# A change to a kernel

A Trainium2 kernel in raw Bass. Each change is traced through the code before it is run; then its result is given, and at the end why.

## The inputs

From the reference program:

~~~python
D_MODEL = 1024
BATCH = 1
SEQ = 256
DEPTH = 2
MEM_LEN = 256
HEAD_DIM = 128
A_HEADS = 8
B_HEADS = 8
A_WIDTH = A_HEADS * HEAD_DIM
B_WIDTH = B_HEADS * HEAD_DIM
EVEN_WIDTH = A_WIDTH + B_WIDTH
EVEN_IN = 3 * A_WIDTH + 3 * B_WIDTH + EVEN_WIDTH
C_WIDTH = D_MODEL
C_BLOCKS = 8
C_BLOCK_DIM = C_WIDTH // C_BLOCKS
CONV_WIDTH = 4
RG_C = 8.0
D_HEADS = 8
D_WIDTH = D_HEADS * HEAD_DIM
ODD_WIDTH = C_WIDTH + D_WIDTH
ODD_IN = C_WIDTH + 3 * D_WIDTH + ODD_WIDTH
HGRN_CHUNK = 32
RET_CHUNK = 64
MOBA_BLOCK = 256
MOBA_TOPK = 3
MOBA_QCHUNK = 16
ROPE_THETA = 500000.0
ROPE_DIM = HEAD_DIM // 4
RET_THETA = 10000.0
XA_HEADS = 4
XA_HEAD_DIM = 128
XA_WIDTH = XA_HEADS * XA_HEAD_DIM
N_EVEN = (DEPTH + 1) // 2
N_ODD = DEPTH // 2
EPS = 1e-6
kernel_name = 'hybrid_hgrn2_moba_rglru_retention'
~~~

The reference program's inputs, by name, type and shape:

~~~text
x: float32 [1, 256, 1024]
mem: float32 [1, 256, 1024]
positions: int32 [1, 256]
hgrn_lb_logits: float32 [3, 1024]
ev_norm: float32 [1, 1024]
ev_w_in: float32 [1, 1024, 8192]
ev_hgrn_gain: float32 [1, 1024]
ev_w_out: float32 [1, 2048, 1024]
od_norm: float32 [1, 1024]
od_w_in: float32 [1, 1024, 6144]
od_conv_w: float32 [1, 4, 1024]
od_conv_b: float32 [1, 1024]
od_rg_wa: float32 [1, 8, 128, 128]
od_rg_ba: float32 [1, 1024]
od_rg_wx: float32 [1, 8, 128, 128]
od_rg_bx: float32 [1, 1024]
od_rg_lambda: float32 [1, 1024]
od_ret_gain: float32 [1, 1024]
od_ret_bias: float32 [1, 1024]
od_w_out: float32 [1, 2048, 1024]
xa_norm: float32 [2, 1024]
xa_mem_norm: float32 [2, 1024]
xa_wq: float32 [2, 1024, 512]
xa_wkv: float32 [2, 1024, 1024]
xa_wo: float32 [2, 512, 1024]
final_norm: float32 [1024]
~~~

## The kernel

This version passes the check below. Parts that the changes do not touch are left out, as marked.

~~~python
from contextlib import ExitStack
import numpy as np
import concourse.bass as bass
from concourse import mybir
F32 = mybir.dt.float32
F32R = mybir.dt.float32r
I32 = mybir.dt.int32
ALU = mybir.AluOpType
ACT = mybir.ActivationFunctionType
AX_X = mybir.AxisListType.X
P = 128
S = 256
D = 1024
KC = D // P
T = S // P
# ... lines 16 to 36 left out
SLABS = []
for _g in range(2):
    SLABS += [("A", "f", "F", _g), ("A", "i", "T", _g), ("A", "q", "F", _g), ("A", "z", "F", _g)]
for _g in range(2):
    SLABS += [("B", "q", "F", _g), ("B", "k", "F", _g), ("B", "v", "T", _g), ("B", "z", "F", _g)]
SLABS += [("OUT0", (0, 0), "T", 0), ("OUT0", (0, 1), "T", 0), ("OUT0", (1, 0), "T", 0), ("OUT0", (1, 1), "T", 0)]
SLABS += [("XA0", "k", "F", 0), ("XA0", "q", "F", 0), ("XA0", "v", "T", 0), ("XA0", "o", "W", 0), ("XA1", "k", "F", 0)]
for _g in range(2):
    SLABS += [("C", "x", "F", _g), ("C", "z", "F", _g)]
for _g in range(2):
    SLABS += [("D", "q", "F", _g), ("D", "k", "F", _g), ("D", "v", "T", _g), ("D", "z", "F", _g)]
SLABS += [("OUT1", (0, 0), "T", 0), ("OUT1", (0, 1), "T", 0), ("OUT1", (1, 0), "T", 0), ("OUT1", (1, 1), "T", 0)]
SLABS += [("XA1", "v", "T", 0), ("XA1", "q", "F", 0), ("XA1", "o", "W", 0)]
NSLAB = len(SLABS)
def slab(stage, part, g=0):
    return [n for n, s in enumerate(SLABS) if s[0] == stage and s[1] == part and s[3] == g][0]
TURN = {}
_t = 0
for _n, (_stage, _part, _kind, _g) in enumerate(SLABS):
    if _stage[:3] == "OUT" and _part[0] == 1:
        TURN[_n] = TURN[_n - 2]
# ... lines 58 to 63 stand in the diff
            return ctx.enter_context(nc.sbuf_tensor(name, shape, dt))
        def sem(name):
            return ctx.enter_context(nc.semaphore(name))
# ... lines 67 to 69 left out
        xT_hi = sb("xT_hi", [P, KC, S], F32R)
        xT_lo = sb("xT_lo", [P, KC, S], F32R)
        y_hi = sb("y_hi", [P, 2 * KC, S], F32R)
        y_lo = sb("y_lo", [P, 2 * KC, S], F32R)
        x_sb = sb("x_residual", [P, T, D])
        memT = sb("memT", [P, KC, S])
        W = sb("work", [P, 6, 1024])
        v_sb = sb("v_rows", [P, T, 512])
# ... lines 78 to 84 left out
        ident = sb("ident", [P, P])
# ... lines 86 to 99 left out
        st = sb("stats", [P, 64])
        def wview(i, n=1):
            return W[:, i:i + n, :].rearrange("p a b -> p (a b)")
        mem_rows = shared[:, :].rearrange("p (t d) -> p t d", t=T)
# ... lines 104 to 107 left out
        fgain = wview(1)
        kx = scan_mask[:, :].rearrange("p (h t) -> p h t", h=4)
        proj = [ctx.enter_context(nc.psum_tensor(f"proj{i}", [P, 512], F32)) for i in range(4)]
        head = [ctx.enter_context(nc.psum_tensor(f"head{i}", [P, 512], F32)) for i in range(4)]
        first_landed = [sem(f"first_landed{q}") for q in range(4)]
        w_landed = [sem(f"w_landed{i}") for i in range(2)]
# ... lines 114 to 119 stand in the diff
        mem_landed = sem("mem_landed")
        gain_landed = sem("gain_landed")
# ... lines 122 to 124 left out
        fgain_landed = sem("fgain_landed")
        out_landed = sem("out_landed")
# ... lines 127 to 140 left out
        row_normed = sem("row_normed")
        sumsq = sem("sumsq")
        inv_ready = sem("inv_ready")
        rstd_ready = sem("rstd_ready")
        normed = sem("normed")
        turned = sem("turned")
        memT_ready = sem("memT_ready")
        xT_hi_ready = sem("xT_hi_ready")
        xT_lo_ready = sem("xT_lo_ready")
        mn_hi_ready = sem("mn_hi_ready")
        mn_lo_ready = sem("mn_lo_ready")
        x_added = sem("x_added")
# ... lines 153 to 197 left out
        last_sumsq = sem("last_sumsq")
        last_root = sem("last_root")
# ... lines 200 to 205 stand in the diff
            return W[:, i, :].rearrange("p (h r c) -> p h r c", h=4, r=4)
        def param(name, k):
            c = PARAM_AT[name] + k
            return prm[:, c:c + 1]
        def dram_slab(n):
            stage, part, kind, g = SLABS[n]
# ... lines 212 to 230 left out
        def raw_quarter(n, q):
            kind = SLABS[n][2]
            r = raw[:, n % 2, :]
            if kind == "F":
                return r.rearrange("p (k c) -> p k c", k=KC)[:, :, P * q:P * q + P]
            if kind == "T":
# ... lines 237 to 239 left out
        def ring_quarter(ring, n, q):
            return ring[:, q, :].rearrange("p (k c) -> p k c", k=KC if SLABS[n][2] == "F" else 2)
        def bank(n, u, half=0):
            return proj[2 * ((TURN[n] + half) % 2) + u]
        def free_of(n, u, half=0):
# ... lines 245 to 255 stand in the diff
            return blocks(2)
        block = ctx.enter_context(nc.Block())
        @block.sync
        def _(sp):
            for t in range(T):
                sp.dma_start(x_sb[:, t, :], I["x"][0][P * t:P * t + P, :]).then_inc(x_landed[t], 16)
            def first_quarter(q):
                sp.dma_start(raw_quarter(0, q), dram_slab(0)[:, :, P * q:P * q + P]).then_inc(first_landed[q], 16)
            for q in range(4):
                first_quarter(q)
            for n in range(1, NSLAB):
                if n == 2:
                    sp.dma_start(const[:], I["shape_constants"]).then_inc(pos_landed, 16)
                    sp.dma_start(memT[:, 0, :].bitcast(I32), I["positions"].broadcast_to([P, S])).then_inc(pos_landed, 16)
                if n >= 2:
                    sp.wait_ge(lo_ready, 4 * (n - 1))
                if n == slab("B", "z", 0):
                    sp.dma_start(mem_rows, I["mem"][0].rearrange("(t p) d -> p t d", p=P)).then_inc(mem_landed, 16)
                if n == slab("C", "x", 0):
                    for m, name in enumerate(("od_rg_wa", "od_rg_wx")):
                        for g in range(2):
                            sp.dma_start(rg_w[:, 2 * g + m], I[name][0][4 * g:4 * g + 4].rearrange(
                                "h i j -> i h j")).then_inc(rg_landed[g], 16)
                sp.dma_start(raw[:, n % 2, :].rearrange("p (k c) -> p k c", k=4 if SLABS[n][2] == "W" else KC),
                             dram_slab(n)).then_inc(w_landed[n % 2], 16)
# ... lines 281 to 292 stand in the diff
            pool.memset(ident[:], 0.0)
            pool.drain()
            pool.affine_select(out=ident[:], in_=ident[:], compare_op=ALU.not_equal, fill=1.0, base=0,
# ... lines 296 to 298 left out
            for name, rows in PARAM_ROWS[1:]:
                src = I[name]
                src = (src.rearrange("(k p) -> k p", p=P) if len(src.shape) == 1 else
                       src.rearrange("a (k p) -> (a k) p", p=P) if len(src.shape) == 2 else
                       src.rearrange("a b (k p) -> (a b k) p", p=P))
                r = PARAM_AT[name]
                t = r // P
                pool.dma_start(prm_rows[r - P * t:r - P * t + rows, t, :], src).then_inc(prm_landed, 16)
# ... lines 307 to 360 left out
            rg_products(0)
            y_low(4)
# ... lines 363 to 368 stand in the diff
                n, q = divmod(4 * n + q + 3, 4)
                if n >= NSLAB:
                    return
                if n == 0:
                    act.wait_ge(first_landed[q], 16)
                elif q == 0:
                    act.wait_ge(w_landed[n % 2], 16 * ((n + 1) // 2))
                if n >= 1:
                    act.wait_ge(quarter_used, 4 * (n - 1) + q + 1)
                act.activation(ring_quarter(w_hi, n, q), raw_quarter(n, q), ACT.Copy).then_inc(hi_ready, 1)
            def square_half(i, src, c):
                if i > 1 and c == 0:
                    act.wait_ge(inv_ready, i - 1)
                for t in range(T):
                    act.drain()
                    last = act.activation(junk[:, 0:512], src[:, t, 512 * c:512 * c + 512], ACT.Square,
                                          accum_out=st[:, 2 * c + t:2 * c + t + 1])
                last.then_inc(sumsq, 1)
            def root(i):
                act.wait_ge(inv_ready, i)
# ... lines 389 to 397 stand in the diff
                    act.activation(y_hi[:, k, :], memT[:, k, :], ACT.Copy,
                                   scale=param("xa_mem_norm", KC * layer + k)).then_inc(mn_hi_ready, 1)
            def silu(n):
                i = {"A": 0, "B": 2, "C": 4, "D": 6}[SLABS[n][0]] + SLABS[n][3]
# ... lines 402 to 409 left out
            def copy_bank(n, u, dst, s):
                filled(act, n, u)
                act.activation(dst, bank(n, u)[:], ACT.Copy).then_inc(s, 1)
                act.drain().then_inc(free_of(n, u), 1)
            def v_rows(n):
                for t in range(T):
                    copy_bank(n, t, v_sb[:, t, :], v_ready)
            def y_high(i):
                G = i % 4
                act.wait_ge(y_ready, i + 1)
                act.activation(y_hi[:, 4 * G:4 * G + 4, :], y_src(i), ACT.Copy).then_inc(y_hi_ready, 1)
            def row_factor(t):
# ... lines 422 to 425 left out
                act.activation(st[:, 4 + t:5 + t], st[:, t:t + 1], ACT.Sqrt, scale=1.0 / D,
                               bias=st[:, 60:61]).then_inc(row_root, 1)
# ... lines 428 to 434 left out
            act.activation(prm[:, 0:KC], proj[2][:, 0:KC], ACT.Copy).then_inc(prm_ready, 1)
# ... lines 436 to 443 left out
            act.activation(prm[:, KC:], proj[2][:, KC:N_ROWS], ACT.Copy).then_inc(prm_ready, 1)
# ... lines 445 to 448 left out
            def squares_a(g):
                for u in range(2):
                    act.wait_ge(o_psum, 2 * g + u + 1)
                    act.activation(W[:, 5, 512 * u:512 * u + 512], head[u][:], ACT.Square).then_inc(o_square, 1)
# ... lines 453 to 458 left out
            def forget_gate(f, g, u):
                filled(act, f, u)
                act.activation(W[:, 0, 512 * u:512 * u + 512], bank(f, u)[:], ACT.Sigmoid).then_inc(f_sig, 1)
# ... lines 462 to 500 left out
            def softmax_exp(i, h, moba):
                act.wait_ge(row_max, i)
                for t in range(T):
# ... lines 504 to 508 left out
                    src = pr if moba else head[h][:, 256 * t:256 * t + 256]
                    act.activation(pr, src, ACT.Exp, bias=st[:, 24 + c:25 + c], scale=SCALE,
                                   accum_out=st[:, 32 + c:33 + c]).then_inc(probs, 1)
            def turn_rows_packed(n, u, w, s):
                filled(act, n, u)
                if w == 0 and u == 0:
                    act.wait_ge(k_ready, SLABS[n][3])
# ... lines 516 to 518 left out
                copy_bank(n, u, W[:, w, 512 * u:512 * u + 512], s)
            def stage_b(g):
                q, k, v, z = (slab("B", c, g) for c in "qkvz")
                ahead(q, 0)
                silu(slab("A", "z", 1) if g == 0 else slab("B", "z", 0))
# ... lines 524 to 534 left out
                    rstd_a(1)
                else:
# ... lines 537 to 547 stand in the diff
                ahead(v, 0)
# ... lines 549 to 560 stand in the diff
                ahead(z, 1)
                softmax_exp(8 * g + 4, 1, True)
# ... lines 563 to 566 left out
            def turned_probs(i, h, cols):
                act.wait_ge(probs_turned, i)
                act.activation(wview(4, 2)[:, cols * h:cols * h + cols], head[h][:, 0:cols], ACT.Copy
                               ).then_inc(probsT_ready, 1)
            def cross_high(layer, u):
                act.wait_ge(o_psum, 8 + 2 * layer + (4 if layer else 0) + u + 1)
                act.activation(y_hi[:, KC + 2 * u:KC + 2 * u + 2, :], head[u][:].rearrange("p (h t) -> p h t", h=2),
                               ACT.Copy).then_inc(y_hi_ready, 1)
            def query(nq, h):
                act.wait_ge(quarter_used, 4 * nq + h + 1)
                act.activation(blocks(0)[:, h, :], bank(nq, h % 2, h // 2)[:, 0:S], ACT.Copy).then_inc(q_rows, 1)
                act.drain().then_inc(free_of(nq, h % 2, h // 2), 1)
            def first_cross():
                nk, nq, nv, no = (slab("XA0", c) for c in "kqvo")
# ... lines 581 to 609 left out
            def last_cross():
                nv, nq, no = (slab("XA1", c) for c in "vqo")
# ... lines 612 to 637 left out
            def norm_high(i):
                act.preload_act_table(ACT.Sqrt)
                act.wait_ge(x_added, 4 * (i - 1))
                square_half(i, x_sb, 1)
                root(i)
            def out_stage(name, layer, i):
# ... lines 644 to 667 left out
                act.wait_ge(x_added, 4 * (i - 1) - 2)
# ... lines 669 to 671 left out
            def wo_stage(no, i):
                for q in range(4):
# ... lines 674 to 676 left out
                    if q == 3:
                        act.wait_ge(x_added, 4 * (i - 1) - 2)
# ... lines 679 to 721 left out
            def root_c(g):
                act.wait_ge(one_minus, g + 1)
                act.activation(wview(3), wview(3), ACT.Sqrt).then_inc(root_ready, 1)
            def stage_c(g):
                cx, z = slab("C", "x", g), slab("C", "z", g)
                cxp = wview(0, 2)[:, 0:4 * (S + 3)].rearrange("p (h t) -> p h t", h=4)
                def rows(u):
# ... lines 729 to 731 left out
                    act.activation(cxp[:, 2 * u:2 * u + 2, 3:S + 3], bank(cx, u)[:].rearrange("p (h t) -> p h t", h=2),
                                   ACT.Copy).then_inc(cx_ready, 1)
# ... lines 734 to 763 left out
            def dm(g, h):
# ... lines 765 to 767 left out
                act.activation(dmask[:, h, :], dist[:], ACT.Exp, scale=const[:, C_LOG_G + i:C_LOG_G + i + 1],
                               bias=st[:, 61:62]).then_inc(dmask_ready, 1)
# ... lines 770 to 775 left out
            def stage_d(g):
# ... lines 777 to 825 left out
                for u in range(2):
                    act.wait_ge(o_psum, 10 + 2 * g + u + 1)
                    act.activation(W[:, 5, 512 * u:512 * u + 512], head[u][:], ACT.Square).then_inc(o_square, 1)
# ... lines 829 to 835 left out
            act.preload_act_table(ACT.Sqrt)
            def last_square(t, c):
                act.wait_ge(x_added, 12 + 2 * t + c + 1)
                act.drain()
                act.activation(junk[:, 0:512], x_sb[:, t, 512 * c:512 * c + 512], ACT.Square,
                               accum_out=st[:, 2 * c + t:2 * c + t + 1]).then_inc(last_sumsq, 1)
            def root_of_tile(t):
                act.wait_ge(first_half_ms, t + 1)
                act.drain()
                act.activation(st[:, 6 + t:7 + t], st[:, 2 + t:3 + t], ACT.Sqrt, scale=1.0 / D,
                               bias=st[:, 4 + t:5 + t]).then_inc(last_root, 1)
            def scaled(t, c):
                act.wait_ge(last_rstd, t + 1)
                act.activation(x_sb[:, t, 512 * c:512 * c + 512], W[:, 2 + t, 512 * c:512 * c + 512], ACT.Copy,
                               scale=st[:, 8 + t:9 + t]).then_inc(fin_act, 1)
            last_square(0, 0)
# ... lines 852 to 862 stand in the diff
            def ahead(n, q):
                n, q = divmod(4 * n + q + 3, 4)
                if n >= NSLAB:
                    return
# ... lines 867 to 882 stand in the diff
                                                 st[:, 6 + t:7 + t], None, ALU.mult)
# ... lines 884 to 891 stand in the diff
                for k in ks:
                    dve.wait_ge(mn_hi_ready, KC * use + k + 1)
                    dve.scalar_tensor_tensor(out=y_lo[:, k, :], in0=memT[:, k, :],
                                             scalar=param("xa_mem_norm", KC * layer + k),
                                             in1=y_hi[:, k, :].bitcast(F32),
                                             op0=ALU.mult, op1=ALU.subtract).then_inc(mn_lo_ready, 1)
            def add_turn(n, c, half=0):
                for t in range(T):
                    filled(dve, n, t, half)
                    dve.tensor_tensor(x_sb[:, t, 512 * c:512 * c + 512], bank(n, t, half)[:],
                                      x_sb[:, t, 512 * c:512 * c + 512], ALU.add).then_inc(x_added, 1)
                dve.drain().then_inc(free_of(n, 0, half), 1)
                dve.nop().then_inc(free_of(n, 1, half), 1)
            dve.memset(st[:, 60:61], EPS)
            dve.memset(st[:, 61:62], float(np.log(SCALE)))
# ... lines 907 to 914 left out
            for t in range(T):
# ... lines 916 to 918 left out
                for c in range(2):
                    dve.tensor_scalar(mem_rows[:, t, 512 * c:512 * c + 512], x_sb[:, t, 512 * c:512 * c + 512],
                                      st[:, 6 + t:7 + t], None, ALU.mult).then_inc(row_normed, 1)
# ... lines 922 to 1021 left out
            def stage_a(g):
# ... lines 1023 to 1079 left out
                for h in range(4):
                    dve.wait_ge(att_psum, 4 * g + h + 1)
                    dve.copy_predicated(att[:, h, :], seen[:], head[h][:, 0:3 * P]).then_inc(att_ready, 1)
# ... lines 1083 to 1124 left out
            def gated_b(g):
                dve.wait_ge(z_ready, 2 * (3 + g))
                for u in range(2):
                    dve.wait_ge(o_psum, 4 + 2 * g + u + 1)
                    last = dve.tensor_tensor(W[:, 3, 512 * u:512 * u + 512], head[u][:],
                                             zs[:, 2 * u:2 * u + 2, :].rearrange("p h t -> p (h t)"), ALU.mult)
                last.then_inc(y_ready, 1)
            def stage_b(g):
                q, k, v, z = (slab("B", c, g) for c in "qkvz")
# ... lines 1134 to 1138 left out
                    gated_b(0)
                ahead(k, 0)
# ... lines 1141 to 1149 stand in the diff
                ahead(v, 2)
                ahead(v, 3)
# ... lines 1152 to 1173 left out
            def first_cross():
                nk, nq, nv, no = (slab("XA0", c) for c in "kqvo")
# ... lines 1176 to 1199 left out
            def last_cross():
                nv, nq, no = (slab("XA1", c) for c in "vqo")
# ... lines 1202 to 1311 left out
            def rope_full(n, u, w, done, i):
                dve.wait_ge(halves_swapped, i)
                src = bank(n, u)[:].rearrange("p (h t) -> p h t", h=2)
                dst = blocks(w)[:, 2 * u:2 * u + 2, :]
# ... lines 1316 to 1319 left out
                dve.tensor_tensor(dst, dst, tmp, ALU.add).then_inc(done, 1)
# ... lines 1321 to 1335 left out
            def decayed(g, hs):
                for h in hs:
# ... lines 1338 to 1340 left out
                    dve.tensor_tensor(att[:, h, :], head[h][:, 0:384], dmask[:, h, :], ALU.mult).then_inc(att_ready, 1)
            def centred_rows(n, t):
                filled(dve, n, t)
                src = bank(n, t)[:].rearrange("p (h d) -> p h d", h=4)
                dve.tensor_reduce(v_sum[:, t, :, 0], src, AX_X, ALU.add)
                dve.drain()
                dve.scalar_tensor_tensor(out=v_sb[:, t, :].rearrange("p (h d) -> p h d", h=4),
                                         in0=v_sum[:, t, :, :].broadcast_to([P, 4, P]), scalar=-1.0 / P, in1=src,
                                         op0=ALU.mult, op1=ALU.add).then_inc(v_ready, 1)
                dve.drain().then_inc(free_of(n, t), 1)
            def stage_d(g):
                q, k, v, z = (slab("D", c, g) for c in "qkvz")
# ... lines 1353 to 1355 left out
                    gated_d(0)
                ahead(q, 2)
# ... lines 1358 to 1365 stand in the diff
                if g == 0:
                    one_minus_a2(1)
# ... lines 1368 to 1380 left out
                ahead(z, 3)
            def add_last(t, c):
# ... lines 1383 to 1390 stand in the diff
                dve.tensor_scalar(st[:, 4 + t:5 + t], st[:, t:t + 1], 1.0 / D, EPS, ALU.mult, ALU.add
                                  ).then_inc(first_half_ms, 1)
            def factor(t):
                dve.wait_ge(last_root, t + 1)
                dve.reciprocal(st[:, 8 + t:9 + t], st[:, 6 + t:7 + t]).then_inc(last_rstd, 1)
            def scaled(t, c):
                dve.drain()
                dve.tensor_scalar(x_sb[:, t, 512 * c:512 * c + 512], W[:, 2 + t, 512 * c:512 * c + 512],
                                  st[:, 8 + t:9 + t], None, ALU.mult).then_inc(fin_ready, 1)
            stage_c(0)
            stage_c(1)
            stage_d(0)
# ... lines 1403 to 1416 stand in the diff
        @block.tensor
        def _(pe):
# ... lines 1419 to 1425 left out
            def quarter_f(n, q, x_hi=xT_hi, x_lo=xT_lo, norm=None, four_banks=False, ks=range(KC)):
                if four_banks:
                    u, half, col = q % 2, q // 2, 0
                    if ks[0] == 0:
# ... lines 1430 to 1435 left out
                dst = bank(n, u, half)[:, col:col + S]
                wh, wl = ring_quarter(w_hi, n, q), ring_quarter(w_lo, n, q)
                for k in ks:
                    if norm is not None:
                        pe.wait_ge(xT_lo_ready, KC * norm + k + 1)
                    pe.matmul(dst, wh[:, k, :], x_hi[:, k, :], start=(k == 0), stop=False)
                    pe.matmul(dst, wh[:, k, :], x_lo[:, k, :], start=False, stop=False)
                    last = pe.matmul(dst, wl[:, k, :], x_hi[:, k, :], start=False, stop=(k == KC - 1))
                if ks[-1] == KC - 1:
                    last.then_inc(quarter_used, 1)
            def quarter_t(n, q, x_hi, x_lo, k0, half=0, start=True, stop=True):
                first = start and (q % 2 == 0 if SLABS[n][2] == "W" else q == 0)
                final = stop and (q % 2 == 1 if SLABS[n][2] == "W" else q == 3)
                if first:
                    for t in range(T):
# ... lines 1451 to 1453 left out
                for t in range(T):
                    dst = bank(n, t, half)[:]
                    tok = slice(P * t, P * t + P)
                    for k in range(2):
# ... lines 1458 to 1463 stand in the diff
                if pair == 0:
# ... lines 1465 to 1467 left out
                dst = bank(n, t, half)[:]
                tok = slice(P * t, P * t + P)
                for k in range(2):
                    kc = KC + 2 * pair + k
                    pe.matmul(dst, y_hi[:, kc, tok], wh[:, k, :], start=(pair == 0 and k == 0), stop=False)
                    pe.matmul(dst, y_lo[:, kc, tok], wh[:, k, :], start=False, stop=False)
                    last = pe.matmul(dst, y_hi[:, kc, tok], wl[:, k, :], start=False, stop=(pair == 1 and k == 1))
                if pair:
                    last.then_inc(last_filled, 1)
            def slab_f(n, qs=range(4), x=(xT_hi, xT_lo), norm=None):
                for q in qs:
                    quarter_f(n, q, x[0], x[1], norm=norm if q == 0 else None)
# ... lines 1480 to 1494 stand in the diff
            pe.wait_ge(masks_ready, 1)
            warm_up(6)
# ... lines 1497 to 1508 stand in the diff
                pe.wait_ge(hi_ready, 1)
                dst = bank(n, 0)[:, 0:S]
                wh, wl = ring_quarter(w_hi, n, 0), ring_quarter(w_lo, n, 0)
                for k in range(KC):
                    pe.wait_ge(xT_lo_ready, k + 1)
                    pe.matmul(dst, wh[:, k, :], xT_hi[:, k, :], start=(k == 0), stop=False)
                    pe.matmul(dst, wh[:, k, :], xT_lo[:, k, :], start=False, stop=False)
                pe.wait_ge(first_lo, 1)
                for k in range(KC):
# ... lines 1518 to 1524 stand in the diff
                pe.wait_ge(prm_landed, 16 * (len(PARAM_ROWS) - 1))
                pe.transpose(proj[2][:, 0:P], prm_rows[:, 0, :], ident[:])
                pe.transpose(proj[2][:, P:N_ROWS], prm_rows[0:N_ROWS - P, 1, :], ident[0:N_ROWS - P, 0:N_ROWS - P]
                             ).then_inc(prm_turned, 1)
                slab_f(n, [2, 3])
# ... lines 1530 to 1536 left out
            def mean_square_a(g):
                for u in range(2):
                    pe.wait_ge(o_square, 2 * g + u + 1)
                    pe.matmul(head[2 + u][:], avg[:], W[:, 5, 512 * u:512 * u + 512], start=True, stop=True
# ... lines 1541 to 1578 left out
            def values_out(h, spans):
                dst = head[h // 2][:, S * (h % 2):S * (h % 2) + S]
# ... lines 1581 to 1599 left out
            def stage_b(g):
                q, k, v, z = (slab("B", c, g) for c in "qkvz")
                if g == 0:
                    slab_f(q, [0])
                    mean_square_a(1)
                    slab_f(q, [1, 2, 3])
                    slab_f(k)
                    slab_t(v)
                else:
                    slab_f(q, [0, 1])
                    turn_probs_b(0)
                    slab_f(q, [2])
# ... lines 1612 to 1621 stand in the diff
                pe.wait_ge(q_ready, g + 1)
                pe.wait_ge(k_ready, g + 1)
                pe.wait_ge(y_ready, 2 + g)
                for h in range(4):
                    pe.matmul(head[h][:, 0:P], W[:, 0, S * h:S * h + P], W[:, 1, S * h:S * h + P],
                              start=True, stop=True)
                    pe.matmul(head[h][:, P:3 * P], W[:, 0, S * h + P:S * h + S], W[:, 1, S * h:S * h + S],
                              start=True, stop=True).then_inc(scores, 1)
                slab_f(z, [1, 2, 3])
            def out_proj(name, layer):
                n = slab(name, (0, 0))
                done = 4 if layer == 0 else 10
                pe.wait_ge(y_lo_ready, done - 2)
                slab_t(n, [0], x=(y_hi, y_lo), stop=False)
                if layer:
                    mean_square_d(1)
                slab_t(n, [1], x=(y_hi, y_lo), stop=False)
# ... lines 1639 to 1648 left out
            def score(h, layer):
# ... lines 1650 to 1652 left out
                for t in range(T):
                    last = pe.matmul(head[h][:, S * t:S * t + S], W[:, 0, S * h + P * t:S * h + P * t + P],
                                     kx[:, h, :], start=True, stop=True)
                last.then_inc(scores, 1)
            def turn_probs(h, layer):
                pe.wait_ge(probs_norm, 8 + 4 * layer + h + 1)
                for t in range(T):
                    for kt in range(T):
                        last = pe.transpose(head[h][:, S * kt + P * t:S * kt + P * t + P],
                                            wview(2, 2)[:, 512 * h + S * t + P * kt:512 * h + S * t + P * kt + P],
                                            ident[:])
# ... lines 1664 to 1668 left out
                if h % 2:
                    last.then_inc(o_psum, 1)
# ... lines 1671 to 1678 stand in the diff
                        score(q - 1, 0)
                slab_t(nv, [0], x=(y_hi, y_lo))
                score(3, 0)
                slab_t(nv, [1, 2], x=(y_hi, y_lo))
                for h in range(2):
                    turn_probs(h, 0)
                slab_t(nv, [3], x=(y_hi, y_lo))
# ... lines 1686 to 1690 left out
                for q in range(4):
                    if q < 2:
                        pe.wait_ge(y_lo_ready, 5 + q)
                    quarter_t(no, q, y_hi, y_lo, KC + 2 * (q % 2), half=q // 2)
# ... lines 1695 to 1702 stand in the diff
                query(1)
                score(0, 1)
# ... lines 1705 to 1729 left out
                for t in range(T):
# ... lines 1731 to 1734 left out
            stage_b(0)
            stage_b(1)
# ... lines 1737 to 1744 stand in the diff
                    for h in range(4):
                        if m == 0 and h % 2 == 0:
                            pe.wait_ge(xf_ready, 2 * g + h // 2 + 1)
                        last = pe.matmul(head[2 * m + h // 2][:, S * (h % 2):S * (h % 2) + S], rg_w[:, 2 * g + m, h, :],
# ... lines 1749 to 1751 left out
            def stage_c(g):
                cx, z = slab("C", "x", g), slab("C", "z", g)
                slab_f(cx, norm=2 if g == 0 else None)
                slab_f(z)
# ... lines 1756 to 1824 left out
~~~

## The check

Each version is built for the chip and then run in the instruction-level simulator with its race detector on. The run must end, and the outputs must be finite and agree with the reference within bounds. A version can fail by a data race, a semaphore race, a deadlock, NaN or inf, wrong values, a read of memory that it has not written, or a refusal by the build. The simulator fills memory that was never written with NaN and refuses most reads of bytes that still belong to an earlier tile.

## Change 1, to the kernel above

~~~diff
--- before.py
+++ after.py
@@ -58,6 +58,8 @@
     else:
         TURN[_n] = _t
         _t += 2 if _kind == "W" or (_stage[:2] == "XA" and _part == "q") else 1
+ROW_SLABS = [n for n, (_stage, _part, _kind, _g) in enumerate(SLABS)
+             if _kind == "T" and not (_stage[:3] == "OUT" and _part[0] == 0)]
 def hybrid_trunk(nc, I, out):
     with ExitStack() as ctx:
         def sb(name, shape, dt=F32):
@@ -114,6 +116,7 @@
         hi_ready = sem("hi_ready")
         lo_ready = sem("lo_ready")
         quarter_used = sem("quarter_used")
+        first_tile_filled = sem("first_tile_filled")
         bank_free = [sem(f"bank_free{i}") for i in range(4)]
         x_landed = [sem(f"x_landed{t}") for t in range(T)]
         a_squared = sem("a_squared")
@@ -200,6 +203,8 @@
         last_rstd = sem("last_rstd")
         fin_ready = sem("fin_ready")
         fin_act = sem("fin_act")
+        fin_pool = sem("fin_pool")
+        first_tile_gained = sem("first_tile_gained")
         def blocks(i):
             return W[:, i, :].rearrange("p (h t) -> p h t", h=4)
         def pairs(i):
@@ -245,11 +250,16 @@
             return bank_free[2 * ((TURN[n] + half) % 2) + u]
         def filled(eng, n, u, half=0):
             kind = SLABS[n][2]
+            if kind == "T" and u == 0:
+                eng.wait_ge(first_tile_filled, ROW_SLABS.index(n) + 1)
+                return
             eng.wait_ge(quarter_used, 4 * n + (2 * u + 2 if kind == "F" else 2 * half + 2 if kind == "W" else 4))
         def y_src(i):
             if i == 5:
                 return late_row.rearrange("p (h t) -> p h t", h=4)
             return blocks((4, 4, 3, 3, 2, None, 2, 2)[i])
+        def turned_at(k):
+            return head[k % 4][:, S * (k // 4):S * (k // 4) + S]
         def conv_out(g):
             if g:
                 return v_sb[:, :, :].rearrange("p t c -> p (t c)").rearrange("p (h t) -> p h t", h=4)
@@ -281,12 +291,12 @@
             sp.wait_ge(turned, 4 * 5)
             sp.dma_start(fgain, I["final_norm"].rearrange("(a d) -> a d", a=1).broadcast_to([P, D])
                          ).then_inc(fgain_landed, 16)
-            sp.wait_ge(fin_act, 1)
-            sp.dma_start(out[0][0:P, 0:512], x_sb[:, 0, 0:512]).then_inc(out_landed, 16)
             sp.wait_ge(fin_ready, 1)
             sp.dma_start(out[0][0:P, 512:1024], x_sb[:, 0, 512:1024]).then_inc(out_landed, 16)
             sp.wait_ge(fin_ready, 2)
             sp.dma_start(out[0][P:S, 0:512], x_sb[:, 1, 0:512]).then_inc(out_landed, 16)
+            sp.wait_ge(fin_pool, 1)
+            sp.dma_start(out[0][0:P, 0:512], x_sb[:, 0, 0:512]).then_inc(out_landed, 16)
             sp.wait_ge(out_landed, 16 * 4)
         @block.gpsimd
         def _(pool):
@@ -363,6 +373,16 @@
             rg_products(1)
             for i in range(5, 8):
                 y_low(i)
+            def first_tile_gain(c):
+                pool.wait_ge(x_added, 12 + c + 1)
+                pool.tensor_tensor(W[:, 2, 512 * c:512 * c + 512], x_sb[:, 0, 512 * c:512 * c + 512],
+                                   fgain[:, 512 * c:512 * c + 512], ALU.mult).then_inc(first_tile_gained, 1)
+            pool.wait_ge(fgain_landed, 16)
+            first_tile_gain(0)
+            first_tile_gain(1)
+            pool.wait_ge(last_rstd, 1)
+            pool.drain()
+            pool.tensor_scalar(x_sb[:, 0, 0:512], W[:, 2, 0:512], st[:, 8:9], None, ALU.mult).then_inc(fin_pool, 1)
         @block.scalar
         def _(act):
             def ahead(n, q):
@@ -389,9 +409,11 @@
                 act.activation(st[:, 6:8], st[:, 4:6], ACT.Sqrt).then_inc(rstd_ready, 1)
             def xT_high(i, j0, gain, gk):
                 for k in range(KC):
-                    if k % 2 == 0:
-                        act.wait_ge(turned, j0 + k // 2 + 1)
-                    act.activation(xT_hi[:, k, :], head[k // 2][:, S * (k % 2):S * (k % 2) + S], ACT.Copy,
+                    if k < 4:
+                        act.wait_ge(turned, j0 + k + 1)
+                    else:
+                        act.wait_ge(xT_lo_ready, KC * i + k - 3)
+                    act.activation(xT_hi[:, k, :], turned_at(k), ACT.Copy,
                                    scale=param(gain, gk + k)).then_inc(xT_hi_ready, 1)
             def mn_high(layer):
                 for k in range(KC):
@@ -537,11 +559,11 @@
                     act.wait_ge(mem_landed, 16)
                     square_half(1, mem_rows, 0)
                     square_half(1, mem_rows, 1)
+                    act.preload_act_table(ACT.Sqrt)
                 ahead(k, 2)
+                if g:
+                    root(1)
                 turn_rows_packed(k, 0, 1, k_rows)
-                if g:
-                    act.preload_act_table(ACT.Sqrt)
-                    root(1)
                 ahead(k, 3)
                 if g == 0:
                     y_high(1)
@@ -549,12 +571,12 @@
                 turn_rows_packed(k, 1, 1, k_rows)
                 ahead(v, 1)
                 ahead(v, 2)
+                ahead(v, 3)
                 if g:
                     for j in range(4):
                         act.wait_ge(turned, 4 + j + 1)
-                        act.activation(memT[:, 2 * j:2 * j + 2, :], head[j][:].rearrange("p (k t) -> p k t", k=2),
+                        act.activation(memT[:, j:KC:4, :], head[j][:].rearrange("p (k t) -> p k t", k=2),
                                        ACT.Copy).then_inc(memT_ready, 1)
-                ahead(v, 3)
                 ahead(z, 0)
                 v_rows(v)
                 softmax_exp(8 * g + 2, 0, True)
@@ -852,11 +874,10 @@
             last_square(0, 1)
             root_of_tile(0)
             last_square(1, 0)
-            scaled(0, 0)
             last_square(1, 1)
             root_of_tile(1)
             scaled(1, 1)
-            act.wait_ge(fin_act, 2)
+            act.wait_ge(fin_act, 1)
             act.dma_start(out[0][P:S, 512:1024], x_sb[:, 1, 512:1024]).then_inc(out_landed, 16)
         @block.vector
         def _(dve):
@@ -867,16 +888,20 @@
                 dve.wait_ge(hi_ready, 4 * n + q + 1)
                 dve.tensor_tensor(ring_quarter(w_lo, n, q), raw_quarter(n, q),
                                   ring_quarter(w_hi, n, q).bitcast(F32), ALU.subtract).then_inc(lo_ready, 1)
-            def rstd(i):
+            def rstd(i, wait=True):
                 dve.wait_ge(sumsq, 2 * (i + 1))
                 dve.tensor_tensor(st[:, 4:6], st[:, 0:2], st[:, 2:4], ALU.add)
                 dve.drain()
                 dve.tensor_scalar(st[:, 4:6], st[:, 4:6], 1.0 / D, EPS, ALU.mult, ALU.add)
                 dve.drain()
                 dve.reciprocal(st[:, 4:6], st[:, 4:6]).then_inc(inv_ready, 1)
-                dve.wait_ge(rstd_ready, i + 1)
-            def norm_rows(i, src, dst):
-                rstd(i - 1)
+                if wait:
+                    dve.wait_ge(rstd_ready, i + 1)
+            def norm_rows(i, src, dst, factor=True):
+                if factor:
+                    rstd(i - 1)
+                else:
+                    dve.wait_ge(rstd_ready, i)
                 for c in range(2):
                     for t in range(T):
                         last = dve.tensor_scalar(dst[:, t, 512 * c:512 * c + 512], src[:, t, 512 * c:512 * c + 512],
@@ -884,8 +909,8 @@
                     last.then_inc(normed, 1)
             def xT_low(i, gain, gk):
                 for k in range(KC):
-                    dve.wait_ge(xT_hi_ready, KC * i + k - k % 2 + 2)
-                    dve.scalar_tensor_tensor(out=xT_lo[:, k, :], in0=head[k // 2][:, S * (k % 2):S * (k % 2) + S],
+                    dve.wait_ge(xT_hi_ready, KC * i + k + 1)
+                    dve.scalar_tensor_tensor(out=xT_lo[:, k, :], in0=turned_at(k),
                                              scalar=param(gain, gk + k), in1=xT_hi[:, k, :].bitcast(F32),
                                              op0=ALU.mult, op1=ALU.subtract).then_inc(xT_lo_ready, 1)
             def mn_low(layer, use, ks):
@@ -1141,9 +1166,11 @@
                 ahead(k, 1)
                 if g == 0:
                     gated_a(1)
+                if g:
+                    rstd(0, wait=False)
                 ahead(k, 2)
                 if g:
-                    norm_rows(1, mem_rows, mem_rows)
+                    norm_rows(1, mem_rows, mem_rows, factor=False)
                 rope_moba(0, q_rows, q_ready, 2 * g + 2, k, 3)
                 ahead(v, 0)
                 rope_moba(1, k_rows, k_ready, 2 * g + 2, v, 1)
@@ -1358,8 +1385,8 @@
                 rope_full(q, 0, 0, q_ready, 4 * g + 1)
                 ahead(q, 3)
                 ahead(k, 0)
+                ahead(k, 1)
                 rope_full(q, 1, 0, q_ready, 4 * g + 2)
-                ahead(k, 1)
                 ahead(k, 2)
                 rope_full(k, 0, 1, k_ready, 4 * g + 3)
                 ahead(k, 3)
@@ -1383,8 +1410,9 @@
                 dve.wait_ge(last_filled, 2 * t + c + 1)
                 dve.tensor_tensor(x_sb[:, t, 512 * c:512 * c + 512], bank(NSLAB - 1, t, c)[:],
                                   x_sb[:, t, 512 * c:512 * c + 512], ALU.add).then_inc(x_added, 1)
-                dve.drain()
-                dve.tensor_tensor(W[:, 2 + t, 512 * c:512 * c + 512], x_sb[:, t, 512 * c:512 * c + 512],
+            def last_gain(c):
+                dve.drain()
+                dve.tensor_tensor(W[:, 3, 512 * c:512 * c + 512], x_sb[:, 1, 512 * c:512 * c + 512],
                                   fgain[:, 512 * c:512 * c + 512], ALU.mult)
             def mean_of_first_half(t):
                 dve.wait_ge(last_sumsq, 2 * t + 1)
@@ -1403,14 +1431,17 @@
             stage_d(1)
             out_stage("OUT1", 1, 2)
             last_cross()
-            dve.wait_ge(fgain_landed, 16)
             add_last(0, 0)
             mean_of_first_half(0)
             add_last(0, 1)
             add_last(1, 0)
-            mean_of_first_half(1)
+            dve.wait_ge(fgain_landed, 16)
+            last_gain(0)
             factor(0)
             add_last(1, 1)
+            mean_of_first_half(1)
+            last_gain(1)
+            dve.wait_ge(first_tile_gained, 2)
             scaled(0, 1)
             factor(1)
             scaled(1, 0)
@@ -1458,6 +1489,8 @@
                         pe.matmul(dst, x_hi[:, k0 + k, tok], wh[:, k, :], start=first and k == 0, stop=False)
                         pe.matmul(dst, x_lo[:, k0 + k, tok], wh[:, k, :], start=False, stop=False)
                         last = pe.matmul(dst, x_hi[:, k0 + k, tok], wl[:, k, :], start=False, stop=final and k == 1)
+                    if t == 0 and final and SLABS[n][2] == "T":
+                        last.then_inc(first_tile_filled, 1)
                 last.then_inc(quarter_used, 1)
             def last_products(q, t):
                 n, pair, half = NSLAB - 1, q // 2, q % 2
@@ -1480,15 +1513,13 @@
             def slab_t(n, qs=range(4), x=(xT_hi, xT_lo), k0=0, start=True, stop=True):
                 for q in qs:
                     quarter_t(n, q, x[0], x[1], k0 + 2 * q, start=start, stop=stop)
-            def turn_rows(src, norm, ks=range(KC)):
-                for k in ks:
-                    if k % 4 == 0:
-                        pe.wait_ge(normed, 2 * norm + k // 4 - 1)
-                    for t in range(T):
-                        last = pe.transpose(head[k // 2][:, S * (k % 2) + P * t:S * (k % 2) + P * t + P],
-                                            src[:, t, P * k:P * k + P], ident[:])
-                    if k % 2:
-                        last.then_inc(turned, 1)
+            def turn_rows(src, norm):
+                pe.wait_ge(normed, 2 * norm)
+                for b in range(4):
+                    for k in (b, b + 4):
+                        for t in range(T):
+                            last = pe.transpose(turned_at(k)[:, P * t:P * t + P], src[:, t, P * k:P * k + P], ident[:])
+                    last.then_inc(turned, 1)
             def warm_up(n):
                 for _ in range(n):
                     pe.matmul(proj[3][:, 0:P], ident[:], ident[:], start=True, stop=True)
@@ -1497,12 +1528,12 @@
             pe.wait_ge(gain_landed, 16)
             pe.transpose(proj[2][:, 0:KC], prm_rows[0:KC, 0, :], ident[0:KC, 0:KC]).then_inc(prm_turned, 1)
             for t in range(T):
-                for k in range(KC):
-                    if k % 4 == 0:
-                        pe.wait_ge(row_normed, 2 * t + k // 4 + 1)
-                    last = pe.transpose(head[k // 2][:, S * (k % 2) + P * t:S * (k % 2) + P * t + P],
-                                        mem_rows[:, t, P * k:P * k + P], ident[:])
-                    if t and k % 2:
+                warm_up(3 if t else 5)
+                pe.wait_ge(row_normed, 2 * t + 2)
+                for b in range(4):
+                    for k in (b, b + 4):
+                        last = pe.transpose(turned_at(k)[:, P * t:P * t + P], mem_rows[:, t, P * k:P * k + P], ident[:])
+                    if t:
                         last.then_inc(turned, 1)
             def first_quarter_products(n):
                 take_bank(n, 0)
@@ -1518,7 +1549,6 @@
                     last = pe.matmul(dst, wl[:, k, :], xT_hi[:, k, :], start=False, stop=(k == KC - 1))
                 last.then_inc(quarter_used, 1)
             def first_slab(n):
-                warm_up(10)
                 first_quarter_products(n)
                 slab_f(n, [1])
                 pe.wait_ge(prm_ready, 1)
@@ -1612,10 +1642,10 @@
                     out_b(0)
                     slab_f(q, [3])
                     slab_f(k)
-                    slab_t(v, [0])
+                    slab_t(v, [0, 1])
                     pe.wait_ge(y_ready, 3)
                     turn_rows(mem_rows, 1)
-                    slab_t(v, [1, 2, 3])
+                    slab_t(v, [2, 3])
                 slab_f(z, [0])
                 if g:
                     pe.wait_ge(memT_ready, 4)
@@ -1671,8 +1701,9 @@
             def first_cross():
                 nk, nq, nv, no = (slab("XA0", c) for c in "kqvo")
                 pe.wait_ge(mn_lo_ready, KC)
-                slab_f(nk, x=(y_hi, y_lo))
+                slab_f(nk, [0, 1, 2], x=(y_hi, y_lo))
                 turn_rows(W[:, 0:2, :], 2)
+                slab_f(nk, [3], x=(y_hi, y_lo))
                 for q in range(4):
                     quarter_f(nq, q, norm=1 if q == 0 else None, four_banks=True)
                     if q >= 1:
@@ -1695,8 +1726,9 @@
             def last_cross():
                 nv, nq = (slab("XA1", c) for c in "vq")
                 pe.wait_ge(mn_lo_ready, KC * 3)
-                slab_t(nv, x=(y_hi, y_lo))
+                slab_t(nv, [0, 1, 2], x=(y_hi, y_lo))
                 turn_rows(W[:, 0:2, :], 4)
+                slab_t(nv, [3], x=(y_hi, y_lo))
                 def query(q, ks=range(KC)):
                     quarter_f(nq, q, norm=3 if q == 0 else None, four_banks=True, ks=ks)
                 query(0)
@@ -1737,8 +1769,9 @@
             out_proj("OUT0", 0)
             first_cross()
             pe.wait_ge(mn_lo_ready, 2 * KC)
-            slab_f(slab("XA1", "k"), x=(y_hi, y_lo))
+            slab_f(slab("XA1", "k"), [0, 1, 2], x=(y_hi, y_lo))
             turn_rows(W[:, 0:2, :], 3)
+            slab_f(slab("XA1", "k"), [3], x=(y_hi, y_lo))
             def gates(g):
                 pe.wait_ge(rg_landed[g], 32)
                 for m in range(2):
~~~

### Trace

1. Hunks in order.
 - `ROW_SLABS` lists kind-T slabs except OUT with `_part[0] == 0`.
 - New semaphores are `first_tile_filled`, `fin_pool` and `first_tile_gained`.
 - `filled` gets an early exit for kind T, u = 0. `turned_at(k)` maps chunk k to `head[k % 4]`, half k//4.
 - SP moves the (0,0) output DMA behind `fin_pool`.
 - Pool gains two products into `W[:, 2]` and a scale into `x_sb[:, 0, 0:512]`.
 - `xT_high` and `xT_low` have new waits. In stage B, `root(1)` moves up, `memT[:, j:KC:4]` is written, and `ahead(v, 3)` moves up.
 - The ACT tail loses `scaled(0, 0)`, and its wait becomes `fin_act` 1.
 - DVE splits `rstd` from `norm_rows`, moves `ahead(k, 1)` in stage D, and splits `last_gain` from `add_last`.
 - PE increments the new semaphore, rewrites `turn_rows` and the start-up turns, moves the warm-ups, and shifts three turns before a slab's quarter 3.

2. Do the indices of `first_tile_filled` match? The list starts A i 0, A i 1, B v 0, B v 1, then OUT0 (1,0) and (1,1), XA0 v, and so on. PE increments under `t == 0 and final and SLABS[n][2] == "T"`, with `final = stop and q == 3`. The printed OUT (0,0) calls have `stop=False`, so they do not increment, matching the exclusion. A string part cannot equal 0, and the test is guarded by OUT anyway. `add_turn` must receive a (1,c) slab to see a complete sum; its call is left out. Each complete T slab gives one increment from one engine. XA `o` is kind W and keeps the old wait.

3. Can a reader of the u = 0 bank collide with PE? In quarter 3 PE finishes both k for t = 0, increments on that matmul, then writes `bank(n, 1)`, another bank. A later slab takes bank 0 only after its `bank_free`. The Trainium skill says matmuls complete in program order, so the increment covers all earlier partial sums. `last` is rebound at t = 1, so `quarter_used` stays on a different instruction.

4. Are the turned chunks where readers expect them? For b = 0, PE writes k = 0 at columns 0:256 and k = 4 at 256:512 of head[0], then increments. For b = 3 it writes k = 3 and 7. ACT's k = 0 waits j0+1, and k = 3 waits j0+4. The memT copy of head[j] goes to chunks j and j+4: for j = 1, `1:8:4` gives 1 and 5. Shapes are [P, 2, 256] on both sides.

5. Do ACT and DVE meet in a head bank? DVE's k waits `xT_hi_ready` at KC*i+k+1, so ACT's k is done; ACT may then be at k+1 to k+3, in other banks. ACT's k = 4 (bank 0) waits `xT_lo_ready` at KC*i+1, so DVE's k = 0 is done. ACT's k = 7 waits KC*i+4. DVE's k = 4 follows ACT's k = 4. No ACT-DVE overlap in one bank follows. PE moves to bank b+1 before signalled bank b matters.

6. Does that handshake deadlock? ACT at k = 4 needs DVE to start `xT_low` without needing anything ACT does later. Inside the two functions the order is hi 0, lo 0, hi 4, lo 4, acyclic. What precedes `xT_low` in each stage is left out, so that remains a residual risk.

7. Start-up: `row_normed` rises once per (t, c), so 2t+2 means both halves of tile t. `turned` rises only at t = 1, four times, as before. Warm-ups write proj[3], while the gain transpose sits in proj[2] and the first products use proj[0]. `ident` is ready by `masks_ready`.

8. Is `turn_rows` waiting for the right count? norm = 1 waits 2; norm = 4 waits 8. Two increments per `norm_rows` give exactly those. The total of `turned` is 20, and SP's `4 * 5` wait before overwriting W[:, 1] with fgain still covers the last read.

9. Stage B, g = 1. ACT squares, preloads, does `ahead(k, 2)`, then `root(1)` waits `inv_ready` 1. DVE does `ahead(k, 1)`, waits `sumsq` 2, inverts, then does `ahead(k, 2)`. ACT's `ahead(k, 2)` produces (v,1) and waits `quarter_used` 4k+2, which PE reaches in `slab_f(k)`. `norm_rows(..., factor=False)` waits `rstd_ready` 1. No cycle.

10. The moved `ahead(v, 3)` on ACT produces (z,2) and waits 4v+3, which is v quarter 2. PE reaches it after `turn_rows(mem_rows, 1)`, needing `y_ready` 3 and `normed` 2. Both come from DVE code before its later needs; neither needs memT. PE's v quarters 0 and 1 need (v,1), made by `ahead(k, 2)` on both engines ahead of `norm_rows`. Quarters 2 and 3 come from `ahead(k, 3)` and `ahead(v, 0)`. PE waits `memT_ready` 4 only after z quarter 0, whose hi part is already issued. It closes.

11. Turns before quarter 3 in XA0 k, XA1 k and XA1 v: a cycle needs DVE or ACT to demand quarter 3 before `normed`, either by `filled` at u = 1 or by `ahead(next, 0)`. `ahead(nk, 3)` makes the next slab's quarter 2 and asks only for quarter 2 used, which is satisfied. The exact placement is in lines left out. In XA0 k, the y_hi chunks read late by quarter 3 are next replaced by a later `mn_high` whose guard is also left out.

12. Stage D: DVE's `ahead(k, 1)` needs (v,0), hence ACT after k quarter 0. The k slab uses the other bank pair from q, so q's second rope is not needed for it. ACT's order there is left out.

13. Tail, DVE: add(0,0), mean 0, add(0,1), add(1,0), gain 0, factor 0, add(1,1), mean 1, gain 1. ACT: squares (0,0) and (0,1), root 0, squares (1,0) and (1,1), root 1. Square (1,0) is the third `last_sumsq`, and mean 1 waits 3. Factor 0 waits root 0, which needs only x_added 14 and mean 0. Root 1 waits mean 1. Acyclic.

14. Tail, Pool: the gains wait `x_added` 13 and 14 plus fgain. Earlier PE reads of W[:, 2] precede the last products in PE order, which `x_added` implies. The scale waits `last_rstd` 1 after `root_of_tile(0)`, so ACT's reads of x_sb tile 0 are over; `pool.drain()` covers W[:, 2] on its own lanes. All operands are SBUF, legal for Pool. DVE's `scaled(0, 1)` reads W[:, 2, 512:1024] after `first_tile_gained` 2.

15. Does ACT's `scaled(1, 1)` see W[:, 3, 512:1024]? `last_gain(1)` is followed by the drain in `scaled(0, 1)`, then `factor(1)` raises `last_rstd` to 2. Covered. fgain is awaited before `last_gain(0)`. Outputs: three SP DMAs and one on ACT make 64; `fin_ready` 1 and 2 keep their order; `fin_act` now peaks at 1, as awaited.

16. Weighing: no printed line produces a fault. The riskiest new access is ACT's read of the upper half of a head bank that DVE reads too, closed by `act.wait_ge(xT_lo_ready, KC * i + k - 3)`. Doubt lies in a deadlock through unseen orders around the cross stages and stage D. The forecast is a pass.

Verdict before the run: it passes the check (chance of passing: 83 in 100).

### Result

The version passed the check. It also gave the right result on a Trainium2 chip.

## Why change 1 passed

A near version failed with a data race:

~~~text
PsumBankConflict: PSUM bank conflict (core 0): DVE READ(head0) and the earlier Activation READ(head0) both use PSUM bank 4, partitions 0-31, and nothing orders them: the earlier instruction is Activation instruction #9 and engine DVE is only synchronized with Activation instructions through #8.
Prior Instruction I-277 : ACT Activation out=[dt.float32r@xT_hi_set+256:[[2048, 128], [1, 256]]] in=[dt.float32@head0_set+256:[[512, 128], [1, 256]], 0, dt.float32@prm_set+1:[[160, 128], [1, 1]], 0] func=ActivationFunctionType.Copy  update:S[xT_hi_ready]++1
[cut]
~~~

From that version to this one (the hunks that bear on the fault; 3 others are left out):

~~~diff
--- before.py
+++ after.py
@@ -259,4 +259,6 @@
                 return late_row.rearrange("p (h t) -> p h t", h=4)
             return blocks((4, 4, 3, 3, 2, None, 2, 2)[i])
+        def turned_at(k):
+            return head[k % 4][:, S * (k // 4):S * (k // 4) + S]
         def conv_out(g):
             if g:
@@ -408,7 +410,9 @@
             def xT_high(i, j0, gain, gk):
                 for k in range(KC):
-                    if k % 2 == 0:
-                        act.wait_ge(turned, j0 + k // 2 + 1)
-                    act.activation(xT_hi[:, k, :], head[k // 2][:, S * (k % 2):S * (k % 2) + S], ACT.Copy,
+                    if k < 4:
+                        act.wait_ge(turned, j0 + k + 1)
+                    else:
+                        act.wait_ge(xT_lo_ready, KC * i + k - 3)
+                    act.activation(xT_hi[:, k, :], turned_at(k), ACT.Copy,
                                    scale=param(gain, gk + k)).then_inc(xT_hi_ready, 1)
             def mn_high(layer):
@@ -906,6 +910,6 @@
             def xT_low(i, gain, gk):
                 for k in range(KC):
-                    dve.wait_ge(xT_hi_ready, KC * i + k + 1 if i == 0 else KC * i + k - k % 2 + 2)
-                    dve.scalar_tensor_tensor(out=xT_lo[:, k, :], in0=head[k // 2][:, S * (k % 2):S * (k % 2) + S],
+                    dve.wait_ge(xT_hi_ready, KC * i + k + 1)
+                    dve.scalar_tensor_tensor(out=xT_lo[:, k, :], in0=turned_at(k),
                                              scalar=param(gain, gk + k), in1=xT_hi[:, k, :].bitcast(F32),
                                              op0=ALU.mult, op1=ALU.subtract).then_inc(xT_lo_ready, 1)
~~~

The easiest place to break is the eight-chunk handover in which both ACT and DVE read the `head` banks. The rule comes from the Trainium skill's PSUM page and from the message: two engines may not be in one bank and quadrant together, even when both only read.

The near version kept `head[k // 2]`, so chunks 0 and 1 shared head0, while for i = 0 DVE waited only for `KC * i + k + 1`. DVE's read of chunk 0 therefore needed one ACT copy. ACT's next copy, chunk 1, also reads head0 and nothing orders it with DVE. The message shows this: I-277 writes `xT_hi_set+256` from `head0_set+256`, and DVE is synchronized only through ACT #8, not #9. The DVE read is likely chunk 0's.

Here `turned_at` uses `head[k % 4]`, so chunks k and k+4 share a bank. With the same DVE wait, ACT can move on to k+1, k+2 and k+3, all in other banks. Before it returns to that bank, `act.wait_ge(xT_lo_ready, KC * i + k - 3)` requires DVE to have finished chunk k-4. DVE's chunk 4 in turn waits for ACT's chunk 4. The version before the change was protected by `k - k % 2 + 2`, which made DVE wait for both copies of a bank.

The trace in hindsight. The forecast was right. Step 5 decided it: the bank map and the two waits keep ACT and DVE apart, and step 16 names the same wait as the riskiest place. Recounted, one step is partly false: step 11 says that a reader can demand quarter 3 through `filled` only at u = 1. That holds for the two kind-F slabs, but XA1 v is kind T, and there `filled` at u = 0 waits for `first_tile_filled`, which PE raises only in quarter 3. The slip does not change the forecast. Steps 6, 11 and 12 left possible deadlocks open because the lines around the norms, the cross stages and stage D are left out; the passing run settles that none occurs. Step 14's claim that earlier PE reads of `W[:, 2]` are over also leaned on unseen lines, and the simulator's race detector raised nothing there.

To carry over. When a per-chunk wait between two engines reading PSUM is loosened, list which bank each engine may be in at every allowed semaphore value, and check that the leading engine waits for the other before it returns to a bank.
